# A change to a kernel

A Trainium2 kernel in Tile. Each change is traced through the code before it is run; then its result is given, and at the end why.

## The inputs

From the reference program:

~~~python
D_MODEL = 1024
BATCH = 1
SEQ = 256
DEPTH = 4
DEC_BATCH = 8
DEC_SEQ = 4
PAST_LEN = 2048
PAGE_SIZE = 128
N_MIXERS = 3
N_S5_LAYERS = (DEPTH + 2) // 3
N_LRU_LAYERS = (DEPTH + 1) // 3
N_GDN_LAYERS = DEPTH // 3
RMS_EPS = 1e-6
L2_EPS = 1e-6
S5_WIDTH = D_MODEL
S5_GROUP_CH = 16
S5_GROUPS = S5_WIDTH // S5_GROUP_CH
S5_STATE = 64
S5_SCAN_CHUNK = 128
LRU_BLOCK = 128
LRU_WIDTH = (4 * D_MODEL // 3) // LRU_BLOCK * LRU_BLOCK
LRU_BLOCKS = LRU_WIDTH // LRU_BLOCK
LRU_C = 8.0
CONV_WIDTH = 4
GDN_DK = 128
GDN_DV = 128
GDN_HEADS = D_MODEL // 128
GDN_KEY_DIM = GDN_HEADS * GDN_DK
GDN_VAL_DIM = GDN_HEADS * GDN_DV
GDN_CONV_DIM = 2 * GDN_KEY_DIM + GDN_VAL_DIM
GDN_PROJ_DIM = GDN_CONV_DIM + GDN_VAL_DIM + 2 * GDN_HEADS
GDN_CHUNK = 64
FFN_HIDDEN = ((8 * D_MODEL // 3 + 127) // 128) * 128
FFN_CONV_WIDTH = 3
kernel_name = 'hybrid_s5_rglru_gdn_convffn_step'
~~~

The reference program's inputs, by name, type and shape:

~~~text
x_prompt: float32 [1, 256, 1024]
x_sample: float32 [8, 4, 1024]
state_s5_re: float32 [2, 8, 64, 64]
state_s5_im: float32 [2, 8, 64, 64]
state_lru: float32 [1, 8, 1280]
state_lru_conv: float32 [1, 8, 3, 1280]
state_gdn: float32 [1, 8, 8, 128, 128]
state_gdn_conv: float32 [1, 8, 3, 3072]
state_ffn_conv: float32 [4, 8, 2, 5632]
norm_mix: float32 [4, 1024]
norm_ffn: float32 [4, 1024]
norm_final: float32 [1024]
s5_w_in: float32 [2, 1024, 1024]
s5_a_re: float32 [2, 64, 64]
s5_a_im: float32 [2, 64, 64]
s5_log_dt: float32 [2, 64]
s5_b_re: float32 [2, 64, 64, 16]
s5_b_im: float32 [2, 64, 64, 16]
s5_c_re: float32 [2, 64, 16, 64]
s5_c_im: float32 [2, 64, 16, 64]
s5_d: float32 [2, 1024]
s5_w_glu: float32 [2, 1024, 2048]
lru_w_in: float32 [1, 1024, 2560]
lru_conv_w: float32 [1, 4, 1280]
lru_conv_b: float32 [1, 1280]
lru_w_gate_a: float32 [1, 10, 128, 128]
lru_b_gate_a: float32 [1, 1280]
lru_w_gate_x: float32 [1, 10, 128, 128]
lru_b_gate_x: float32 [1, 1280]
lru_lambda: float32 [1, 1280]
lru_w_out: float32 [1, 1280, 1024]
gdn_w_in: float32 [1, 1024, 4112]
gdn_conv_w: float32 [1, 4, 3072]
gdn_a_log: float32 [1, 8]
gdn_dt_bias: float32 [1, 8]
gdn_norm: float32 [1, 128]
gdn_w_out: float32 [1, 1024, 1024]
ffn_w_up: float32 [4, 1024, 5632]
ffn_conv_w: float32 [4, 3, 5632]
ffn_conv_b: float32 [4, 5632]
ffn_w_down: float32 [4, 2816, 1024]
~~~

## The kernel

This version passes the check below. Parts that the changes do not touch are left out, as marked.

~~~python
import math
from contextlib import ExitStack
from types import SimpleNamespace
import numpy as np
import concourse.bass as bass
from concourse import mybir
F32 = mybir.dt.float32
F32R = mybir.dt.float32r
I32 = mybir.dt.int32
AF = mybir.ActivationFunctionType
ALU = mybir.AluOpType
PSUM = bass.MemoryType.PSUM
P = 128
D = 1024
KD = D // P
NB, NT = 8, 4
NS = NB * NT
SEQ = 256
T = NS + SEQ
# ... lines 20 to 22 left out
KL = LW // P
# ... lines 24 to 33 left out
OE, CE = 0, 'a'
# ... lines 35 to 52 left out
def hinted(gen, hint, n=1):
    for i, _ in enumerate(gen):
        if i % n == n - 1:
            yield hint
# ... lines 57 to 71 left out
SEEN = {
# ... lines 73 to 78 left out
class Trace:
# ... lines 80 to 82 left out
    def region(t):
        (step, n), *rest = t.ap
        p, o = divmod(t.offset, step)
        return p, p + n, o, o + 1 + sum((c - 1) * s for s, c in rest)
    def free(self, kind, writes, reads):
        at = 0.0
        for ts, w in ((writes, True), (reads, False)):
# ... lines 90 to 97 stand in the diff
            for t in ts:
                r = self.region(t)
                a, b, c, d = r
                old = self.tiles.setdefault(self.place.get(t.name, t.name), [])
                if w:
                    old[:] = [o for o in old if not (a <= o[0][0] and o[0][1] <= b and c <= o[0][2] and o[0][3] <= d)]
                else:
                    old[:] = [o for o in old if o[1] or o[0] != r or o[2] != kind]
                old.append((r, w, kind, end))
# ... lines 107 to 110 left out
class Eng:
    BASE = {"v": (68.0, 1.042), "a": (98.0, 0.833), "g": (150.0, 2.25)}
    POINTER = {"v": 60.0, "a": 160.0}
    def __init__(self, net, real, kind):
        self.net, self.real, self.kind, self.t = net, real, kind, 0.0
        self.cols, self.table, self.through = {}, (), [0.0] * 16
    def price(self, n, name=""):
        base, per = self.BASE[self.kind]
# ... lines 119 to 127 left out
    def end(self, n, name="", shared=True):
        c = self.price(n, name)
        return self.net.gap(self.kind, max(self.t, self.net.now), c, shared) + c
    def product(self, name, w, x, at, free):
# ... lines 132 to 138 left out
        at = at or (0, 0)
# ... lines 140 to 143 left out
        end = start + 3.0 + c * rate
# ... lines 145 to 148 left out
        for p in part:
            self.through[p] = end
        self.t = start + (c * n / 16 + 50.0) * rate if n < 16 else end
        return end
# ... lines 153 to 155 left out
    def __getattr__(self, name):
        f = getattr(self.real, name)
        def call(*a, **k):
            out = k["out"] if "out" in k else a[0]
            n = math.prod(out.shape[1:])
            args = [b for b in (*a, *k.values()) if hasattr(b, "ap")]
            writes = [b for b in args if b is out or b is k.get("accum_out")]
            reads = [b for b in args if not any(b is w for w in writes)]
            free = self.net.trace.free(self.kind, writes, reads)
            if self.kind == "pe":
                end = self.product(name, a[1], a[2], k.get("tile_position"), free)
            else:
                fn = a[2] if len(a) > 2 else None
                if self.kind == "a" and any(fn in s for s in SETS) and fn not in self.table:
                    self.t += 1283.0
                    self.table = next(s for s in SETS if fn in s)
                c = self.price(n, name)
# ... lines 173 to 179 stand in the diff
                end = self.t = start + c
                if shared:
                    self.net.locks[self.kind].append((start, end))
            self.net.trace.note(self.kind, writes, reads, end)
            self.net.booked(end)
            return f(*a, **k)
        return call
class Parts:
    def __init__(self, n):
        self.n, self.tiles = n, {}
    def put(self, i, t):
        self.tiles[i] = t
    def __getitem__(self, key):
        _, k, o = key
        return self.tiles[k // self.n][:, k % self.n, o]
class Ring:
    def __init__(self, net, tiles):
        self.net, self.free, self.line, self.kept = net, [(0.0, t) for t in tiles], [], []
    def ready(self, n=1):
        return sum(at <= self.net.now for at, _ in self.free) >= n
    def pop(self):
        self.free.sort(key=lambda f: f[0])
        return self.free.pop(0)[1]
    def get(self, n=1, first=False):
        me = [self.net.rank - 100 * first]
        at = sum(o[0] <= me[0] for o in self.line)
        self.line.insert(at, me)
        while self.line[0] is not me or not self.ready(n):
            yield
        self.line.pop(0)
        t = [self.pop() for _ in range(n)]
        return t if n > 1 else t[0]
    def withdraw(self, tiles):
        self.kept, self.aside = [id(t) for t in tiles], []
        free, self.free = self.free, []
        self.free = [f for f in free if id(f[1]) not in self.kept]
# ... lines 216 to 218 left out
        self.kept = []
    def put(self, *tiles):
        for t in tiles:
            (self.aside if id(t) in self.kept else self.free).append((self.net.fin, t))
class Net:
    def __init__(self, ctx, tc, a, o):
        self.ctx, self.tc, self.a, self.o = ctx, tc, a, o
# ... lines 226 to 232 left out
        self.count, self.idled, self.fin, self.spare, self.slack, self.rank, self.bias = 0, 0, 0.0, 2, {9: 1000.0}, 0, 0.0
        self.marks = {}
        self.warm = []
        self.trace = Trace()
        self.tasks = []
# ... lines 238 to 245 left out
        psum = ctx.enter_context(tc.tile_pool(name="ps", bufs=1, space=PSUM))
        self.banks = Ring(self, [psum.tile([P, 512], F32, name=f"ps{i}") for i in range(4)])
        self.more = None
# ... lines 249 to 251 left out
        self.ident = c.tile([P, P], F32, name="ident")
        self.busy = c.tile([P, P], F32R, name="busy")
        self.ones = self.busy.bitcast(F32)
        G = self.g
# ... lines 256 to 262 left out
        self.xs = ctx.enter_context(tc.tile_pool(name="xs", bufs=1))
# ... lines 264 to 271 left out
        self.more = ExitStack()
# ... lines 273 to 278 left out
    def dma(self, out, in_):
        w, r = ([t] if t.space != bass.MemoryType.DRAM else [] for t in (out, in_))
        self.dget = max(self.dget, self.trace.free("d", w, r), self.now) + 475.0
        self.dput = max(self.dput, self.dget + 100.0) + math.prod(out.shape) * 4 / 360.0
        self.trace.note("d", w, r, self.dput + 1500.0)
        self.sync.dma_start(out, in_)
        return self.dput + 1500.0
    def load(self, key, *pairs):
        self.marks[key] = max([self.dma(t, self.a[n] if isinstance(n, str) else n) for t, n in pairs])
    def bounce(self, scr, src, dst):
        self.fin = self.dma(scr, src)
        yield
        for b in range(4):
            at = self.dma(dst[32 * b : 32 * b + 32], scr[:, b].rearrange("(a c) n -> c a n", c=32))
        self.fin = at
        yield
    @property
    def now(self):
        return self.pe.t
    def gap(self, kind, at, c, shared):
        if not shared or kind == "a":
            return at
        other = self.locks["g" if kind == "v" else "v"]
        other[:] = [l for l in other if l[1] > self.now - 5000.0]
        for a, b in sorted(other):
            if a < at + c and at < b:
                at = b
        return at
    def booked(self, t):
        self.count += 1
        self.fin = max(self.fin, t + LAT)
    def mark(self, *keys):
        for k in keys:
            self.marks[k] = self.fin
    def marked(self, *keys):
        return all(self.marks.get(k, math.inf) <= self.now for k in keys)
    def after(self, *keys):
        while not self.marked(*keys):
            yield
    def spawn(self, gen, at=0.0, rank=None):
        rank = self.rank if rank is None else rank
        self.tasks.append(SimpleNamespace(gen=gen, ready=max(at, self.fin, self.now + LAT), rank=rank))
        self.tasks.sort(key=lambda t: t.rank)
# ... lines 322 to 328 stand in the diff
            )
        for t in list(self.tasks):
            if t.ready > self.now or max(self.v.t, self.act.t - 500.0) > self.now + self.slack.get(int(t.rank), math.inf):
                continue
            self.fin, self.rank = self.now, t.rank
            try:
                hint = next(t.gen)
            except StopIteration:
                self.tasks.remove(t)
            else:
                t.ready = self.fin if hint is None else hint.t - LAT
        self.fin, self.rank = self.now, 0
    def idle(self):
        n = self.count
        self.tick()
        if self.count == n:
            self.pe.t += 50.0
            self.idled += 1
            assert self.idled < 20000, [where(t.gen) for t in self.tasks]
        else:
            self.idled = 0
    def drain(self):
        while self.tasks:
            self.idle()
    def best(self, n, kinds="vg", name="", shared=True):
        return min(
            (e for e in (self.act, self.v, self.g) if e.kind in kinds),
            key=lambda e: e.end(n, name, shared) - (self.bias if e is self.g else 0.0),
        )
    def copy(self, out, in_, kinds="va"):
        e = self.best(math.prod(out.shape[1:]), kinds, "tensor_copy", in_.space != PSUM)
        if e is self.act:
            e.activation(out, in_, AF.Copy)
        else:
            e.tensor_copy(out, in_)
    def copies(self, pairs, kinds="vag"):
        e = self.best(len(pairs) * math.prod(pairs[0][0].shape[1:]), kinds)
        for out, in_ in pairs:
# ... lines 367 to 372 stand in the diff
        e = self.best(n * k, kinds.replace("a", ""))
        if "a" in kinds and A.end(0) + n * A.price(k) < e.end(n * k):
            for i in range(n):
                A.activation(out[:, i], in_[:, i], AF.Copy, scale=s[:, i : i + 1])
        else:
            e.tensor_tensor(out, in_, bc(s, k), op=ALU.mult)
    def ring(self, pool, shape, name, n=2, dt=F32):
        return Ring(self, [pool.tile(shape, dt, name=f"{name}{i}") for i in range(n)])
    def plan(self, name, ms, k):
        for m in ms:
            for k0, k1 in ksplit(k):
                self.units.append((name, m, k0, k1))
# ... lines 385 to 387 left out
    def freed(self, u):
        return (self.over if self.whole(u) else self.cutl) > u
    def width(self, u):
        return (self.units[u][3] - self.units[u][2]) * P
    def ahead(self):
        n = len(self.units)
        V, G, A = self.v, self.g, self.act
# ... lines 395 to 442 left out
    def gemm(self, name, ms, nk, rh, rl, ready=None):
        sp = ksplit(nk)
        jobs, out = [], []
        for m in ms:
            while len(self.banks.free) <= self.spare or not self.banks.ready():
                self.idle()
            bank = self.banks.pop()
            out.append(bank)
            jobs.append([bank[:, :T], 0])
            for ks in sp:
                w = self.take(name, m, ks)
                late = []
# ... lines 455 to 471 left out
        self.over = self.used
        self.fin = self.now
        return out
    def part(self, job, w, i, k, nk, rh, rl, late=None):
        o = slice(i * P, (i + 1) * P)
        (hi, lo), ps, n, mm = w, job[0], job[1], self.pe.matmul
# ... lines 478 to 483 left out
        if late is not None and n in (0, nk - 1):
# ... lines 485 to 487 left out
    def norm_tile(self, m, gi):
        A = self.act
# ... lines 490 to 515 left out
        V, w = self.v, self.work
        i = w.tile(shape, I32, name="rsi", tag=tag + "i")
        V.tensor_single_scalar(i, v.bitcast(I32), 1, op=ALU.arith_shift_right)
# ... lines 519 to 529 left out
        V, w = self.v, self.work
        yield from self.after(("n", gi, KD - 2), ("n", gi, KD - 1))
        ps = yield from self.banks.get()
# ... lines 533 to 551 left out
        ps = yield from self.banks.get()
# ... lines 553 to 573 left out
        V = self.v
        V.tensor_tensor(ds, four(ps), four(self.rstd), op=ALU.mult)
        V.tensor_tensor(dp, ps[:, NS:T], self.rstd[:, NS:], op=ALU.mult)
        self.banks.put(ps)
    def split(self, hi, lo, src, ring=None):
# ... lines 579 to 581 left out
    def ffn(self, li, gi, beside=()):
        tc, V, G, A = self.tc, self.v, self.g, self.act
        H = 2
# ... lines 585 to 587 left out
        with ExitStack() as es:
# ... lines 589 to 604 left out
            def up(half, m, ps):
# ... lines 606 to 627 left out
                pr = yield from prs.get()
# ... lines 629 to 653 left out
        V = self.v
        def t(n, dt=F32):
            return pool.tile(list(x.shape), dt, name=n, tag=f"{tag}{n}", bufs=1)
# ... lines 657 to 661 left out
        V.tensor_single_scalar(s, kf.bitcast(I32), 23, op=ALU.logical_shift_left)
# ... lines 663 to 669 left out
        V.scalar_tensor_tensor(p, p, 1.0, s.bitcast(F32), op0=ALU.add, op1=ALU.mult)
        yield
    def horner_ops(self, p, z, c):
        V = self.v
# ... lines 674 to 679 left out
        V = self.v
        def t(n):
            return pool.tile(list(z.shape), F32, name=n, tag=tag + n, bufs=1)
# ... lines 683 to 686 left out
        V.tensor_tensor(n, n, z, op=ALU.min)
# ... lines 688 to 691 left out
        V = self.v
# ... lines 693 to 696 left out
        V.tensor_tensor(s, s, y, op=ALU.mult)
        yield
        V.tensor_tensor(q, s, s, op=ALU.mult)
        yield
        yield from self.horner_ops(p, q, [2.0 / k for k in range(19, 1, -2)])
        V.scalar_tensor_tensor(p, p, 2.0, s, op0=ALU.add, op1=ALU.mult)
        yield
        V.tensor_tensor(p, p, m, op=ALU.add)
        yield
    def lru(self, gi):
        tc, V, G, A = self.tc, self.v, self.g, self.act
        g0 = 2
        H = 3
# ... lines 710 to 713 left out
        with ExitStack() as es:
# ... lines 715 to 718 left out
            par, hist, h0 = ct("par", [P, KL, 8]), ct("hist", [P, KL, NB * H]), ct("h0", [P, KL, NB])
# ... lines 720 to 809 left out
            def gate(m, ps):
# ... lines 811 to 816 left out
                pr = yield from prs.get()
# ... lines 818 to 845 left out
            while not self.marked("lf"):
                self.idle()
# ... lines 848 to 853 left out
    def cmul(self, o, x, y, a, b):
        V = self.v
        sh = list(x.shape)
        V.tensor_tensor(a, x, y[:, 0].unsqueeze(1).to_broadcast(sh), op=ALU.mult)
        V.tensor_tensor(b, x, y[:, 1].unsqueeze(1).to_broadcast(sh), op=ALU.mult)
        yield
# ... lines 860 to 878 stand in the diff
            den, u1, u2, ca, cb = t("den"), *(c.tile([P, 2, Q], F32, name=x) for x in ("u1", "u2", "ca", "cb"))
            u1r, u1i = u1[:, 0], u1[:, 1]
            t2, t3, am = t("t2"), t("t3"), t("am")
# ... lines 882 to 891 left out
            def radius():
                V.tensor_tensor(t0, are, dt, op=ALU.mult)
                yield
                yield from self.exp_ops(rho, t0, c, "x1")
                V.tensor_tensor(s.rho4, rho, rho, op=ALU.mult)
                yield
                V.tensor_tensor(s.rho4, s.rho4, s.rho4, op=ALU.mult)
# ... lines 899 to 960 left out
        def unit(m, a, b):
# ... lines 962 to 967 left out
            V.tensor_tensor(m, m, b.unsqueeze(1).to_broadcast([P, 2, Q]), op=ALU.mult)
            yield
        def double(q0, q1, k, a, b):
            e = ee[:, :, q0:q1, :]
            return self.cmul(
                e[:, :, :, k : 2 * k], e[:, :, :, :k], e[:, :, :, k - 1 : k].to_broadcast([P, 2, q1 - q0, k]), a, b
            )
        def few():
            a, b = (x.rearrange("p i (q k) -> p i q k", q=Q) for x in spare)
            yield from self.after(("se", li))
            for k in (1, 2, 4, 8, 16):
                if k in (1, 4, 16):
                    yield from unit(ee[:, :, :, k - 1], a[:, :, :, 0], b[:, 0, :, 0])
                if k < 16:
                    yield from double(0, Q, k, a[:, :, :, :k], b[:, :, :, :k])
            self.mark(("s16", li))
        def many(ranges):
            a, b = (x.rearrange("p i (q k) -> p i q k", q=8) for x in spare)
            yield from self.after(("s16", li))
            for q0 in ranges:
# ... lines 988 to 995 stand in the diff
        g0 = 2 * li
        j = li // 3
        Q = 32
        L = 4
        NCK = T // L
        NP = SEQ // L
        with ExitStack() as es:
            s = tables
            c = es.enter_context(tc.tile_pool(name="s5c", bufs=1))
            def ct(n, shape, dt=F32):
                return c.tile(shape, dt, name=n)
            def phases(t):
                return t.rearrange("p (n k) -> p k n", k=L)
            X = [P, 2, 4, NP]
            gh, gl = ct("gh", [P, KD, T], F32R), ct("gl", [P, KD, T], F32R)
            h0, fin = ct("h0", [P, 2, Q, NB]), ct("fin", [P, 2, Q, NB + 1])
            dr = es.enter_context(tc.tile_pool(name="s5d", bufs=1, space=bass.MemoryType.DRAM))
            scr = [dr.tile([P, 4, NCK], F32, name=f"scr{i}") for i in range(3)]
            srcs = self.ring(c, [P, 2, 2, 4, 32], "src", 2)
            cis = self.ring(c, [P, 3, 4, 32], "ci", 2)
            dd, unit = ct("dd", [P, KD]), ct("unit", [P, 32])
            wts = self.ring(c, [P, 7 * 32], "wt")
            cas = self.ring(c, [P, 2, 4, L, 32], "ca")
            vxs = self.ring(c, [P, 2, 4, L, 32], "vx")
            sss = self.ring(c, [P, 2, 4, NCK + 1], "ss")
            vts = self.ring(c, [P, 4, 2, P], "vt")
            tts = self.ring(c, [P, L, 4, 32], "tt", 4)
            rrs = self.ring(c, [P, 4, NCK], "rr", 4)
            us = self.ring(c, [P, L, NCK], "u")
            gs = self.ring(c, [P, T], "g")
            pas = self.ring(c, [P, 2, 4, L, 16], "pa", 3)
            oas = self.ring(c, [P, 2, 4, L, 16], "oa")
            xs = self.ring(c, X, "x", 4)
            zs = self.ring(c, X, "z", 1)
            r4s = self.ring(c, X, "r4", 1)
            twos = Ring(self, [])
            more = self.xs.tile([P, KD * T], F32, name="sx", tag="xl")
            rrs.free += [(0.0, more[:, T * n : T * n + T].rearrange("p (q n) -> p q n", q=4)) for n in range(4)]
            vts.free.append((0.0, more[:, 4 * T : 4 * T + 1024].rearrange("p (q i n) -> p q i n", q=4, i=2)))
            def doubles():
# ... lines 1036 to 1046 stand in the diff
            src = {}
# ... lines 1048 to 1068 stand in the diff
                G.memset(w[:, P:], 0.0)
            for q in range(4):
                G.tensor_copy(unit[32 * q : 32 * q + 32, :], self.ident[32 * q : 32 * q + 32, 32 * q : 32 * q + 32])
            self.load(("sh", li), (h0, f"s5_h0{j}"))
            HALF = [(slice(64 * g, 64 * g + 64), slice(16 * g, 16 * g + 16)) for g in (0, 1)]
            S = [P, 2, 4, L, 16]
            def co(x, m):
# ... lines 1076 to 1097 stand in the diff
                pas.put(pa)
                yield
                yield from self.after(("sc", li, m))
                A.activation(ci[:, 2], ci[:, 1], AF.Copy, scale=-1.0)
                yield
                ps = yield from self.banks.get()
                for q in range(4):
                    for i in range(2):
                        PE.matmul(
                            ps[32 * q : 32 * q + 32, :P], ci[:, 2 * i, q], v[:, i, q].rearrange("p t c -> p (t c)"),
                            start=i == 0, stop=i == 1, tile_position=(0, 32 * q),
# ... lines 1109 to 1116 stand in the diff
                for r in range(2):
                    ps = yield from self.banks.get()
                    for q in range(2):
                        for i in range(2):
                            o = P * (2 * q + i)
                            PE.transpose(ps[:, o : o + P], v[:, i, 2 * r + q].rearrange("p t c -> p (t c)"), self.ident)
                    yield
                    self.copy(vt[:, 2 * r : 2 * r + 2].rearrange("p q i n -> p (q i n)"), ps, CE)
                    self.banks.put(ps)
                vxs.put(v)
                preps[m] = vt
                self.mark(("sv", li, m))
                tt = near[m] = yield from tts.get()
                ps = yield from self.banks.get()
                for k in range(L):
                    PE.transpose(ps[:, P * k : P * k + P], w[:, 32 * (3 - k) : 32 * (3 - k) + P], self.ident)
                wts.put(w)
                yield
                self.copy(tt.rearrange("p k q c -> p (k q c)"), ps, CE)
                self.banks.put(ps)
                self.mark(("st", li, m))
# ... lines 1138 to 1155 stand in the diff
                        self.copy(cam[h, i, :, :, o], oa[h, i], "a")
# ... lines 1157 to 1163 stand in the diff
                yield from self.normed(g0)
                u = yield from us.get()
                V.tensor_tensor(u, phases(ps[:, :T]), phases(self.rstd), op=ALU.mult)
                self.banks.put(ps)
# ... lines 1168 to 1174 left out
                pv = bk[:, :, : 4 * NCK].rearrange("p i (q n) -> p i q n", q=4)
                for i in range(2):
                    for q in range(4):
                        PE.matmul(pv[:, i, q, :], vt[:, q, i, :], rr[:, q, :], start=True, stop=True)
                vts.put(vt)
                yield
                yield from self.after(("sr", li, m))
                e_r, e_i = (e[:, q0:q1, :].unsqueeze(1).to_broadcast(X) for e in (s.er, s.ei))
# ... lines 1183 to 1195 stand in the diff
                def f(a):
                    return a.rearrange("p i q n -> p (i q n)")
                V.tensor_tensor_scan(f(y), f(r4), f(x), 0.0, op0=ALU.mult, op1=ALU.add)
                r4s.put(r4)
                yield
                z = yield from zs.get()
                self.tt(x, y, e_r, ALU.mult)
                self.tt(z, y, e_i, ALU.mult)
# ... lines 1204 to 1218 stand in the diff
                    for i in range(3):
                        for q in range(4):
                            o = py[32 * q : 32 * q + 32, k * NCK : (k + 1) * NCK]
                            lhs, rhs = (cam[:, i, q, k, :], ssm[:, i, q, :NCK]) if i < 2 else (tt[:h, k, q, :], rr[:h, q, :])
                            PE.matmul(o, lhs, rhs, start=i == 0, stop=i == 2, tile_position=(0, 32 * q))
                rrs.put(rr)
                tts.put(tt)
                sss.put(ssm)
                cas.put(cam)
# ... lines 1228 to 1235 left out
            def finals():
                yield from self.after(*(("sy", li, m) for m in range(KD)))
                F2 = [P, 2, Q, NB]
                def view(t):
                    return t.rearrange("p i q t c -> p i (q t c)").rearrange("p i (q n) -> p i q n", q=Q)
                pa, pb = yield from pas.get(2)
                a, b = view(pa), view(pb)
                for o, p in ((a, s.pr), (b, s.pi)):
                    self.tt(o, h0, p[:, :, 3].unsqueeze(1).unsqueeze(3).to_broadcast(F2), ALU.mult)
                yield
                self.tt(a[:, 0], a[:, 0], b[:, 1], ALU.subtract)
                self.tt(a[:, 1], a[:, 1], b[:, 0], ALU.add)
                yield
                self.tt(fin[:, :, :, :NB], fin[:, :, :, :NB], a, ALU.add)
                pas.put(pa, pb)
                yield
                self.dma(self.o["s5_st"][j], fin)
                self.mark(("sz", li))
            def glu(m, pv, pg):
# ... lines 1255 to 1258 left out
                V.tensor_tensor(sg, sg, pv[:, :T], op=ALU.mult)
                self.banks.put(pv)
                yield
                self.tt(phases(self.x[:, m, :]), phases(self.x[:, m, :]), sg.rearrange("p (k n) -> p k n", k=L), ALU.add)
                gs.put(sg)
                yield
# ... lines 1265 to 1271 stand in the diff
            self.spawn(loading())
            self.slack = {8: SS[0], 9: SS[1]}
            for m in range(KD):
                self.spawn(prep(m), rank=SR[1] + m / 10 if m > 1 else 0)
# ... lines 1276 to 1279 left out
            for m, ps in enumerate(self.gemm(f"s5_in{j}", range(start), KD, self.xh, self.xl, self.xready(g0))):
                job(m, ps)
            for m in range(start, KD):
# ... lines 1283 to 1287 left out
                while m >= TH and not self.marked(("s2", li, m - TH)):
                    self.idle()
                job(m, *self.gemm(f"s5_in{j}", [m], KD, self.xh, self.xl))
# ... lines 1291 to 1297 stand in the diff
            self.spawn(finals())
            self.slack, self.bias = {9: 1000.0}, 0.0
            self.fresh(gi)
            for m in range(KD):
                while len(pss) < 2:
                    pss += self.gemm(f"s5_glu{j}", [2 * m + len(pss)], KD, gh, gl)
                self.spawn(glu(m, pss.pop(0), pss.pop(0)))
            while not self.marked(("sz", li), ("su", li)):
                self.idle()
# ... lines 1307 to 1314 left out
    def gdn(self, gi):
        tc, V, G, A, PE = self.tc, self.v, self.g, self.act, self.pe
        NH, NTL = 8, 16
        H = 3
# ... lines 1319 to 1321 left out
        with ExitStack() as es:
# ... lines 1323 to 1336 left out
            at, ats = ct("at", [P, NTL, P]), ct("ats", [P, 2, NS])
# ... lines 1338 to 1341 left out
            sk, ss, ssq = (ct(n, [P, 2, NH]) for n in ("sk", "ss", "ssq"))
# ... lines 1343 to 1345 left out
            pk, pb = ct("pk", [P, 7, 2]), ct("pb", [P, 2])
# ... lines 1347 to 1349 left out
            ea, ex, ee, sk3 = ct("ea", [P, NH]), ct("ex", [P, 56]), ct("ee", [P, 56]), ct("sk3", S3)
# ... lines 1351 to 1856 left out
            def sample(hg):
# ... lines 1858 to 1886 left out
                st = yield from sts.get()
# ... lines 1888 to 1896 left out
                src = r
                for n in range(3):
# ... lines 1899 to 1906 left out
                    src = x
# ... lines 1908 to 1938 left out
            def output(hg, st):
                qs, x, _ = (st[:, n] for n in range(3))
# ... lines 1941 to 2022 left out
    def start(self, gi=0):
        self.fresh(gi)
        self.dma(self.gains, self.a["gains"])
        for h in range(0, KD, 4):
            at = self.dma(self.x[:, h : h + 4, :], self.a["x"][:, h : h + 4, :])
# ... lines 2028 to 2030 left out
    def final(self):
        V, PE = self.v, self.pe
# ... lines 2033 to 2072 left out
def layout(i):
# ... lines 2074 to 2096 left out
    for j in range(2):
        def st(v):
# ... lines 2099 to 2154 left out
def build(tc, a, o, layers=("s0", "f0", "l1", "f1", "g2", "f2", "s3", "f3")):
    with ExitStack() as ctx:
        ctx.enter_context(tc.manual_schedule())
        net = Net(ctx, tc, a, o)
        for l in layers:
            i = int(l[1])
            if l[0] == "f":
                net.plan(f"ffn_up{i}", range(2 * KF), KD)
                net.plan(f"ffn_down{i}", range(KD), KF)
            elif l[0] == "l":
                net.plan("lru_in", range(2 * KL), KD)
                net.plan("lru_out", range(KD), KL)
            elif l[0] == "s":
                net.plan(f"s5_in{i // 3}", range(KD), KD)
                net.plan(f"s5_glu{i // 3}", range(2 * KD), KD)
            elif l[0] == "g":
                net.plan("gdn_in", net.gdn_order(), KD)
                net.plan("gdn_out", range(KD), KD)
        gis = [2 * int(l[1]) + (l[0] == "f") for l in layers] + [8]
        tabs = {}
# ... lines 2175 to 2184 stand in the diff
                        net.spawn(t, rank=r)
                if n == 0:
                    net.start(gis[0])
                net.s5(i, gis[n + 1], tabs[i])
                held.close()
# ... lines 2190 to 2197 stand in the diff
                    net.gdn(gis[n + 1])
        net.final()
def states(r, n):
    s = r[:, : NB * n].reshape(-1, NB, n).transpose(1, 2, 0)
    return np.ascontiguousarray(r[:, NB * n :].T[None]), np.ascontiguousarray(s)
def unlayout(r):
    def flat(v):
        return v.transpose(1, 0, 2).reshape(-1, v.shape[2])
# ... lines 2206 to 2234 left out
~~~

## The check

Each version is built for the chip and then run in the instruction-level simulator with its race detector on. The run must end, and the outputs must be finite and agree with the reference within bounds. A version can fail by a data race, a semaphore race, a deadlock, NaN or inf, wrong values, a read of memory that it has not written, or a refusal by the build. The simulator fills memory that was never written with NaN and refuses most reads of bytes that still belong to an earlier tile. Tile gives a tile its slot at its first write; tiles of one tag take their slots in the order in which the code first writes them, while other ready work may be reordered; a deadlock over slots is found when the kernel is built.

## Change 1, to the kernel above

~~~diff
--- before.py
+++ after.py
@@ -90,8 +90,12 @@
             for t in ts:
                 a, b, c, d = self.region(t)
                 for (e, f, g, h), wrote, by, end in self.tiles.get(self.place.get(t.name, t.name), ()):
-                    if (w or wrote) and end + SEEN[by][kind] > at and a < f and e < b and c < h and g < d:
-                        at = end + SEEN[by][kind]
+                    late = end + SEEN[by][kind]
+                    if t.space == PSUM and by != kind:
+                        if late > at and c // 512 <= (h - 1) // 512 and g // 512 <= (d - 1) // 512:
+                            at = late
+                    elif (w or wrote) and late > at and a < f and e < b and c < h and g < d:
+                        at = late
         return at
     def note(self, kind, writes, reads, end):
         for ts, w in ((reads, False), (writes, True)):
@@ -173,7 +177,7 @@
                 if self.kind in "va" and n > 1 and any(math.prod(b.shape[1:]) == 1 for b in reads):
                     c += self.POINTER[self.kind]
                 streams = sum(b.space != PSUM and math.prod(b.shape[1:]) > 1 for b in reads)
-                shared = self.kind == "g" and streams > 0 or self.kind == "v" and (
+                shared = self.kind == "g" and (streams > 0 or name == "memset") or self.kind == "v" and (
                     streams > 1 or streams == 1 and name in SINGLE and out.space != PSUM
                 )
                 start = self.net.gap(self.kind, max(self.t, free), c, shared)
@@ -322,7 +326,10 @@
     def tick(self):
         self.ahead()
         while self.warm and self.pe.cool():
-            bank, alone = self.warm[-1]
+            at = [w for w in self.warm if self.trace.free("pe", [w[0]], []) <= self.now]
+            if not at:
+                break
+            bank, alone = at[-1]
             self.pe.matmul(
                 bank[:, T:].rearrange("p (a c) -> p a c", a=2), self.busy,
                 self.busy[:, : 256 - T // 2].unsqueeze(1).to_broadcast([P, 2, 256 - T // 2]), start=alone, stop=alone,
@@ -367,6 +374,12 @@
             self.copy(out, in_, e.kind)
     def tt(self, out, a, b, op):
         self.best(math.prod(out.shape[1:])).tensor_tensor(out, a, b, op=op)
+    def zero(self, t):
+        n = len(t.shape) - 1
+        a = self.ident[:, :1]
+        for _ in range(n - 1):
+            a = a.unsqueeze(2)
+        self.act.activation(t, a.to_broadcast(list(t.shape)), AF.Copy, scale=0.0)
     def scale(self, out, in_, s, kinds="va"):
         n, k = out.shape[1:]
         A = self.act
@@ -860,19 +873,22 @@
         V.tensor_tensor(o[:, 0], a[:, 0], b[:, 1], op=ALU.subtract)
         V.tensor_tensor(o[:, 1], a[:, 1], b[:, 0], op=ALU.add)
         yield
-    def s5_tables(self, li, es):
+    def s5_tiles(self, c):
+        s = SimpleNamespace(kept={})
+        s.ee, s.five, s.rho4 = (c.tile([P, *k], F32, name=n) for n, k in (("ee", (2, 32, 64)), ("five", (5, 32, 4)), ("rho4", (32,))))
+        s.pp, s.ff, s.npi = s.five[:, 0:2], s.five[:, 2:4], s.five[:, 4]
+        (s.er, s.ei), (s.pr, s.pi), (s.fr, s.fi) = ((z[:, 0], z[:, 1]) for z in (s.ee, s.pp, s.ff))
+        return s
+    def s5_tables(self, li, es, far=None):
         V = self.v
         j, Q, L = li // 3, 32, 4
         c = es.enter_context(self.tc.tile_pool(name=f"s5t{j}", bufs=1))
-        s = SimpleNamespace()
-        def t(n, k=None):
-            return c.tile([P, Q] if k is None else [P, Q, k], F32, name=n)
+        s = self.s5_tiles(c)
+        ee, pp, ff = s.ee, s.pp, s.ff
+        def t(n):
+            return c.tile([P, Q], F32, name=n)
         sc = c.tile([P, 3, Q], F32, name="sc")
         self.load(("ss", li), (sc, f"s5_sc{j}"))
-        ee, pp, ff = (c.tile([P, 2, Q, k], F32, name=n) for n, k in (("ee", 64), ("pp", L), ("ff", L)))
-        (s.er, s.ei), (s.pr, s.pi), (s.fr, s.fi) = ((z[:, 0], z[:, 1]) for z in (ee, pp, ff))
-        s.npi = t("npi", L)
-        s.rho4 = t("rho4")
         def scalars():
             are, aim = sc[:, 0, :], sc[:, 1, :]
             dt, rho, t0, t1, ang, n, z, sn, cs = (t(x) for x in ("dt", "rho", "t0", "t1", "ang", "n", "z", "sn", "cs"))
@@ -988,8 +1004,83 @@
                 for k in (16, 32):
                     yield from double(q0, q0 + 8, k, a[:, :, :, :k], b[:, :, :, :k])
                 self.mark(("sr", li, q0 // 4), ("sr", li, q0 // 4 + 1))
+                if far:
+                    yield
+                    if not q0:
+                        yield from self.after(("sp", li))
+                        self.dma(far.five, s.five)
+                        self.dma(far.rho4, s.rho4)
+                    self.fin = self.dma(far.ee[q0 // 8], ee[:, :, q0 : q0 + 8, :])
+                    self.mark(("sk", li, q0 // 8))
         s.tasks = [hinted(scalars(), V, 3), hinted(few(), V, 3)]
         s.tasks += [hinted(many(range(0, Q, 8)), V, 3)]
+        return s
+    def s5_far(self, pool):
+        def t(n, k):
+            return pool.tile([P, *k], F32, name=n)
+        return SimpleNamespace(
+            ee=[t(f"fe{n}", (2, 8, 64)) for n in range(4)], five=t("f5", (5, 32, 4)), rho4=t("f4", (32,)),
+            mats=[[t(f"{n}{m}", (512,)) for m in range(KD)] for n in ("fp", "fo")],
+        )
+    def s5_again(self, li, es, far, short):
+        j = li // 3
+        s = self.s5_tiles(es.enter_context(self.tc.tile_pool(name=f"s5u{j}", bufs=1)))
+        c = short.enter_context(self.tc.tile_pool(name=f"s5v{j}", bufs=1))
+        srcs, pas = self.ring(c, [P, 2, 2, 4, 32], "src", 2), self.ring(c, [P, 2, 4, 4, 16], "pa", 4)
+        s.done = s.over = False
+        def back():
+            for k in ("sf", "sp", "sr"):
+                for key in [x for x in self.marks if x[0] == k and x[1] == li]:
+                    del self.marks[key]
+            self.load(("sf", li), (s.five, far.five), (s.rho4, far.rho4))
+            self.marks["sp", li] = self.marks["sf", li]
+            yield
+            for n in range(4):
+                yield from self.after(("sm", n + 2))
+                self.load(("sr", li, 2 * n), (s.ee[:, :, 8 * n : 8 * n + 8, :], far.ee[n]))
+                self.marks["sr", li, 2 * n + 1] = self.marks["sr", li, 2 * n]
+                yield
+        def mats():
+            S = [P, 2, 4, 4, 16]
+            def co(x, m):
+                return x[:, 4 * m : 4 * m + 4, :].unsqueeze(1).unsqueeze(4).to_broadcast(S)
+            got = {}
+            def fetch(n):
+                got[n] = srcs.pop()
+                self.load(("sl", li, n), (got[n], self.a[f"s5_bc{j}"][:, 2 * n : 2 * n + 2]))
+            fetch(0)
+            fetch(1)
+            yield from self.after(("sf", li))
+            for m in range(KD):
+                yield from self.after(("sl", li, m // 2))
+                t = got[m // 2][:, m % 2]
+                for i, (a, b) in enumerate(((s.fr, s.fi), (s.pr, s.npi))):
+                    if s.done:
+                        s.over = True
+                        return
+                    src = t[:, :, :, 16 * i : 16 * i + 16].unsqueeze(3).to_broadcast(S)
+                    pa, pb = yield from pas.get(2)
+                    self.tt(pa, co(a, m), src, ALU.mult)
+                    self.tt(pb, co(b, m), src, ALU.mult)
+                    yield
+                    if i:
+                        self.tt(pa[:, 0], pa[:, 0], pb[:, 1], ALU.add)
+                        self.tt(pa[:, 1], pb[:, 0], pa[:, 1], ALU.subtract)
+                    else:
+                        self.tt(pa[:, 0], pa[:, 0], pb[:, 1], ALU.subtract)
+                        self.tt(pa[:, 1], pa[:, 1], pb[:, 0], ALU.add)
+                    pas.put(pb)
+                    yield
+                    self.fin = self.dma(far.mats[i][m], pa.rearrange("p i q t c -> p (i q t c)"))
+                    pas.put(pa)
+                    s.kept[i, m] = far.mats[i][m]
+                    self.mark(("sm", m))
+                srcs.free.append((self.fin, got[m // 2])) if m % 2 else None
+                if m % 2 and m // 2 + 2 < KD // 2:
+                    yield from self.after(("sm", m))
+                    fetch(m // 2 + 2)
+            s.over = True
+        s.tasks = [back(), hinted(mats(), self.v, 1)]
         return s
     def s5(self, li, gi, tables=None):
         tc, V, G, A, PE = self.tc, self.v, self.g, self.act, self.pe
@@ -1036,11 +1127,11 @@
                 yield from self.banks.withdraw(self.others[0])
                 big, small = self.extra((PRS, [P, 2, 512]), (4 - 2 * PRS, [P, 512]))
                 twos.put(*big)
-                self.warm.insert(0, (big[0][:, 1], True))
+                self.warm[:0] = [(big[0][:, i], True) for i in range(2)]
                 self.banks.put(*small)
                 yield from self.after(*(("s2", li, m) for m in range(KD)))
                 yield from twos.get(PRS)
-                del self.warm[0]
+                del self.warm[:2]
                 if small:
                     yield from self.banks.withdraw(small)
                 self.banks.put(*self.extra((4, [P, 512]))[0])
@@ -1048,21 +1139,24 @@
             self.load(("sd", li), (dd, f"s5_d{j}"))
             def loads(n):
                 t = yield from srcs.get()
-                src[n] = [t, 2]
+                src[n] = [t, 0.5 * sum((i, 2 * n + b) not in s.kept for i in range(2) for b in range(2))]
                 self.load(("sl", li, n), (t, self.a[f"s5_bc{j}"][:, 2 * n : 2 * n + 2]))
             def source(m):
                 t = src[m // 2][0][:, m % 2]
                 return t[:, :, :, 0:16], t[:, :, :, 16:32]
+            need = [n for n in range(KD // 2) if not all((i, 2 * n + b) in s.kept for i in range(2) for b in range(2))]
             def used(m):
                 t = src[m // 2]
                 t[1] -= 0.5
                 if not t[1]:
                     srcs.put(t[0])
             for _, v in vxs.free + cas.free:
-                G.memset(v, 0.0)
+                self.zero(v.rearrange("p i q t c -> p (i q t c)"))
+            for _, r in r4s.free:
+                G.memset(r[:, :, :, 0], 0.0)
             for _, v in sss.free:
                 G.memset(v[:, :, :, NB], 0.0)
-            for n in (0, 1):
+            for n in need[:2]:
                 for _ in loads(n):
                     pass
             for _, w in wts.free:
@@ -1076,22 +1170,32 @@
                 return x[:, 4 * m : 4 * m + 4, :].unsqueeze(1).unsqueeze(4).to_broadcast(S)
             def mat(x):
                 return x.unsqueeze(3).to_broadcast(S)
+            def f4(x):
+                return x.rearrange("p i q t c -> p (i q t c)")
             preps, near, outs = {}, {}, {}
             def prep(m):
-                yield from self.after(("sf", li), ("sl", li, m // 2), ("sd", li))
-                bb = source(m)[0]
+                yield from self.after(("sf", li), ("sd", li))
+                if (0, m) not in s.kept:
+                    yield from self.after(("sl", li, m // 2))
+                    bb = source(m)[0]
                 ci = yield from cis.get()
                 self.load(("sc", li, m), (ci[:, 0:2], self.a[f"s5_cp{j}"][:, :, 4 * m : 4 * m + 4, :]))
-                pa, pb = yield from pas.get(2)
-                self.tt(pa, co(s.fr, m), mat(bb), ALU.mult)
-                self.tt(pb, co(s.fi, m), mat(bb), ALU.mult)
-                used(m)
-                yield
-                v = yield from vxs.get()
-                self.tt(pa[:, 0], pa[:, 0], pb[:, 1], ALU.subtract)
-                self.tt(pa[:, 1], pa[:, 1], pb[:, 0], ALU.add)
-                pas.put(pb)
-                yield
+                if (0, m) in s.kept:
+                    pa = yield from pas.get()
+                    self.load(("sn", li, m), (f4(pa), s.kept[0, m]))
+                    yield from self.after(("sn", li, m))
+                    v = yield from vxs.get()
+                else:
+                    pa, pb = yield from pas.get(2)
+                    self.tt(pa, co(s.fr, m), mat(bb), ALU.mult)
+                    self.tt(pb, co(s.fi, m), mat(bb), ALU.mult)
+                    used(m)
+                    yield
+                    v = yield from vxs.get()
+                    self.tt(pa[:, 0], pa[:, 0], pb[:, 1], ALU.subtract)
+                    self.tt(pa[:, 1], pa[:, 1], pb[:, 0], ALU.add)
+                    pas.put(pb)
+                    yield
                 for i in range(2):
                     for h, o in HALF:
                         self.copy(v[h, i, :, :, o], pa[h, i], "a")
@@ -1109,8 +1213,8 @@
                         )
                 yield
                 w = yield from wts.get()
+                A.activation(w[:, :96], ps[:, :96], AF.Copy)
                 V.scalar_tensor_tensor(w[:, 96:P], unit, dd[:, m : m + 1], ps[:, 96:P], op0=ALU.mult, op1=ALU.add)
-                self.copy(w[:, :96], ps[:, :96])
                 self.banks.put(ps)
                 cis.put(ci)
                 vt = yield from vts.get()
@@ -1138,18 +1242,24 @@
             def OUTE(o, a, b, op):
                 (G.tensor_tensor(o, a, b, op=op) if OE else self.tt(o, a, b, op))
             def out(m):
-                yield from self.after(("sp", li), ("sl", li, m // 2))
-                cb = source(m)[1]
-                oa = yield from oas.get()
-                pa = yield from pas.get()
-                OUTE(oa, co(s.pr, m), mat(cb), ALU.mult)
-                OUTE(pa, co(s.npi, m), mat(cb), ALU.mult)
-                used(m)
-                yield
-                OUTE(oa[:, 0], oa[:, 0], pa[:, 1], ALU.add)
-                OUTE(oa[:, 1], pa[:, 0], oa[:, 1], ALU.subtract)
-                pas.put(pa)
-                yield
+                yield from self.after(("sp", li))
+                if (1, m) in s.kept:
+                    oa = yield from oas.get()
+                    self.load(("so", li, m), (f4(oa), s.kept[1, m]))
+                    yield from self.after(("so", li, m))
+                else:
+                    yield from self.after(("sl", li, m // 2))
+                    cb = source(m)[1]
+                    oa = yield from oas.get()
+                    pa = yield from pas.get()
+                    OUTE(oa, co(s.pr, m), mat(cb), ALU.mult)
+                    OUTE(pa, co(s.npi, m), mat(cb), ALU.mult)
+                    used(m)
+                    yield
+                    OUTE(oa[:, 0], oa[:, 0], pa[:, 1], ALU.add)
+                    OUTE(oa[:, 1], pa[:, 0], oa[:, 1], ALU.subtract)
+                    pas.put(pa)
+                    yield
                 cam = yield from cas.get()
                 for i in range(2):
                     for h, o in HALF:
@@ -1157,7 +1267,7 @@
                 oas.put(oa)
                 yield
                 outs[m] = cam
-                self.mark(("so", li, m))
+                self.mark(("sO", li, m))
             def chain(m, ps):
                 q0 = 4 * m
                 q1 = q0 + 4
@@ -1183,13 +1293,13 @@
                 x, y = yield from xs.get(2)
                 for o, e in ((x, e_r), (y, e_i)):
                     V.tensor_tensor(o, pv[:, :, :, NB:], e, op=ALU.mult)
-                A.activation(fin[:, :, q0:q1, :NB], pv[:, :, :, :NB], AF.Copy)
+                V.tensor_copy(fin[:, :, q0:q1, :NB], pv[:, :, :, :NB])
                 twos.put(bk)
                 self.mark(("s2", li, m))
                 r4 = yield from r4s.get()
-                A.activation(r4, s.rho4[:, q0:q1].unsqueeze(1).unsqueeze(3).to_broadcast(X), AF.Copy)
-                yield
-                G.memset(r4[:, :, :, 0], 0.0)
+                rho = s.rho4[:, q0:q1].unsqueeze(1).unsqueeze(3)
+                A.activation(r4[:, :, :, 1:], rho.to_broadcast([P, 2, 4, NP - 1]), AF.Copy)
+                yield
                 self.tt(x[:, 0], x[:, 0], y[:, 1], ALU.add)
                 self.tt(x[:, 1], x[:, 1], y[:, 0], ALU.subtract)
                 yield
@@ -1204,15 +1314,15 @@
                 yield
                 ssm = yield from sss.get()
                 yield from self.after(("sh", li))
-                G.tensor_copy(ssm[:, :, :, 0:NB], h0[:, :, q0:q1, :])
+                self.copy(ssm[:, :, :, 0:NB], h0[:, :, q0:q1, :], CE)
                 self.tt(ssm[:, 0, :, NB + 1 :], x[:, 0], z[:, 1], ALU.subtract)
                 self.tt(ssm[:, 1, :, NB + 1 :], x[:, 1], z[:, 0], ALU.add)
                 xs.put(x, y)
                 zs.put(z)
                 yield
-                yield from self.after(("so", li, m), ("st", li, m))
+                yield from self.after(("sO", li, m), ("st", li, m))
                 cam, tt = outs[m], near[m]
-                G.tensor_copy(fin[:, :, q0:q1, NB], ssm[:, :, :, NCK])
+                self.copy(fin[:, :, q0:q1, NB], ssm[:, :, :, NCK], CE)
                 py = yield from self.banks.get()
                 for k in range(L):
                     h = 32 * (k + 1)
@@ -1265,7 +1375,7 @@
                 yield from self.norm_tile(m, gi)
                 self.mark(("su", li))
             def loading():
-                for n in range(2, KD // 2):
+                for n in need[2:]:
                     yield from loads(n)
             self.spawn(self.norm_rstd(g0), rank=-1)
             self.spare, self.bias = 1, BI
@@ -1291,7 +1401,7 @@
             more = self.xs.tile([P, KD * T], F32, name="sx", tag="xh")
             cas.free.append((0.0, more[:, :1024].rearrange("p (i q k c) -> p i q k c", i=2, q=4, k=L)))
             vts.free.append((0.0, more[:, 1024:2048].rearrange("p (q i n) -> p q i n", q=4, i=2)))
-            G.memset(cas.free[-1][1], 0.0)
+            self.zero(more[:, :1024])
             while not self.marked(*(("sv", li, m) for m in range(GW))):
                 self.idle()
             pss = self.gemm(f"s5_glu{j}", range(GN), KD, gh, gl, lambda k: self.marked(("sy", li, k)))
@@ -2175,10 +2285,11 @@
         def tables(i, es):
             tabs[i] = net.s5_tables(i, es)
             return tabs[i].tasks
-        held = ExitStack()
+        held, far = ExitStack(), None
+        if "s3" in layers[1:] and "f1" in layers and "f2" in layers:
+            far = net.s5_far(ctx.enter_context(tc.tile_pool(name="far", bufs=1, space=bass.MemoryType.DRAM)))
         for n, l in enumerate(layers):
             i = int(l[1])
-            early = l == "f2" and "s3" in layers[n + 1 : n + 2]
             if l[0] == "s":
                 if i not in tabs:
                     for t, r in zip(tables(i, held), (0, *TR)):
@@ -2190,8 +2301,21 @@
             else:
                 if n == 0:
                     net.start(gis[0])
-                if l[0] == "f":
-                    net.ffn(i, gis[n + 1], tables(3, held) if early else ())
+                if far and l == "f1":
+                    with ExitStack() as es:
+                        s = net.s5_tables(3, es, far)
+                        net.ffn(i, gis[n + 1], s.tasks)
+                        while not all(("sk", 3, k) in net.marks for k in range(4)):
+                            net.idle()
+                elif far and l == "f2":
+                    with ExitStack() as es:
+                        tabs[3] = net.s5_again(3, held, far, es)
+                        net.ffn(i, gis[n + 1], tabs[3].tasks)
+                        tabs[3].done = True
+                        while not (tabs[3].over and all(("sr", 3, k) in net.marks for k in range(KD))):
+                            net.idle()
+                elif l[0] == "f":
+                    net.ffn(i, gis[n + 1])
                 elif l[0] == "l":
                     net.lru(gis[n + 1])
                 else:
~~~

### Trace

**Step 1. Hunks in order.**
- `Trace.free`: cross-engine PSUM timing becomes bank-wide (`// 512`). `shared` now covers GpSimd memset.
- `tick`: a warm bank is picked only if free by the model.
- `zero`: new; an ACT Copy of `ident[:, :1]`, broadcast, `scale=0.0`.
- `s5_tiles`: `five` [P,5,32,4] replaces `pp`, `ff`, `npi`. Table tasks may also copy to DRAM.
- `s5_far`, `s5_again`: DRAM tiles, reload, and matrices precomputed during `f2`.
- `doubles`: two warm banks instead of one.
- `s5`: `need`, fractional counts, `zero`, one-time `r4` memset, kept loads in `prep` and `out`, mark `so` split into `so`/`sO`, some copies moved to ACT or Vector.
- `build`: tables in `f1`, reload in `f2`.

**Step 2. The timing model.** `free` returns only a number, so it moves emission order and not semaphores. In `tick` an empty `at` breaks the loop, so it cannot spin. The warm list holds objects accepted by `bank[:, T:]`, and tiles already pass through `region` as operands.

**Step 3. Warm banks.** Does a warm matmul damage `pv`? T = 288, so the warm output is columns 288..511: 2 × (256 − 144) = 224. NCK = 72, so `pv[:, i]` fills columns 0..287 of bank i. A `start=True` warm matmul clears the bank's written bits, which the Trainium skill's PSUM page warns breaks an open group. Every `pv` product is `start=True, stop=True`, so no group is open there, and bits are cleared rather than data. `del self.warm[:2]` follows `twos.get(PRS)` and matches the two inserted entries, provided hidden code inserts nothing in front.

**Step 4. `zero`.** For `vxs` and `cas`, the flattened shape is [P,1024], n = 1, with no unsqueeze; [P,1] broadcasts to 1024. An identity value is 0 or 1, and times 0.0 it gives 0. ACT may read and write SBUF. The extra `more[:, :1024]` is exactly the third `cas` buffer. Where `ident` is first written is left out, but `s5` already copies from it near the same place. Off-diagonal halves of v and cam are never written later: the copies use HALF only. This closes.

**Step 5. `r4`.** The ring has one tile. The memset writes element 0 of each run before any chain, and ACT then writes `[:, :, :, 1:]` with NP − 1 = 63. The source [P,1,4,1] broadcasts to [P,2,4,63]. The scan reads `r4` and writes `y`, so zeros survive eight chains. All 64 positions are written before the first scan.

**Step 6. Tables in `f1`.** `s.five[:, 0:2]` is [P,2,32,4], `[:, 4]` is [P,32,4], and `rho4` is [P,32]: the same shapes as before. `t` lost its second parameter; calls in the hidden part cannot be checked. `self.dma(far.five, s.five)` waits for `("sp", li)`, yet `ff` belongs to `sf`. Can `ff` be unwritten? The order of those marks is left out. The copy happens after `s16` and after the first group's two doublings, six further yields, so the scalar task has probably ended. It remains a risk, not a finding. The four `ee` pieces cover q 0..7, 8..15, 16..23, 24..31, and `build` idles until `sk` 0..3 exist before the pool closes.

**Step 7. Reload marks.** Stale `sf`, `sp`, `sr` for layer 3 exist after `f1`. Could `mats` pass `after(("sf", li))` before the reload? `back` deletes them on its first run, before any yield, and is first in `s.tasks`. `spawn` sorts stably by rank; with ranks not decreasing, `back` goes first. It then sets `sf` to the DMA's modelled end. Ranks inside `ffn` are left out. Emission order has the load ahead of the reads in that case, and Tile orders the tile accesses.

**Step 8. `mats` by hand.** m=0: source 0; i=0 uses `fr`, `fi` with columns 0:16; i=1 uses `pr`, `npi` with 16:32. For i=1 the ops are pa0+pb1 and pb0−pa1, equal to `OUTE`. For i=0 they equal `prep`. Each writes 2·4·4·16 = 512 elements, the size of `far.mats[i][m]`. m=1: source 0 returns and source 2 is fetched after `sm 1`; `pop` finds it. m=3 fetches source 3; m=5 and m=7 fetch nothing. `pas` holds four: two taken, both returned each time.

**Step 9. Early stop.** `back` waits for `sm` 2, 3, 4, 5. If `done` cut `mats` before m=5, `build` would idle to its assertion. The `f2` feed-forward has 44 up tiles over 8 inputs and 8 down tiles over 22, with hi/lo products, well over a hundred microseconds; if `mats` runs beside all of it, sixteen short products with DMAs of a few microseconds should fit. Probable close, not certain.

**Step 10. Stale `sl` marks.** Suppose `mats` stops at m=6, i=0. Sources 0..3 were fetched, and `need = [3]`, loaded at once. In general fetched but unfinished sources are at most two, `m//2` and `m//2+1`, and `need[:2]` reloads just those before `prep` runs. Hence `src[m // 2]` exists. Counts: with only (0,6) kept, 0.5 × 3 = 1.5, and three `used` calls reach 0. With nothing kept it is 2, as before.

**Step 11. Kept loads.** `load` into `f4(pa)` reads a DRAM tile written by an earlier DMA. The Trainium skill's DMA page says a shared queue does not order such a pair and a completion wait is required; the far pool's tiles are tracked, so Tile emits it. The stage copies use `pa`/`oa` after `sn`/`so`. `chain` now waits for `sO`, which `out` marks after `outs[m] = cam`; the printed wait was renamed with it.

**Step 12. Space and legality.** During `f2`: ee 16384 + five 2560 + rho4 128 = 19072 bytes, src 4096, pa 8192, in all 31360 per partition. The old tables held about 19 KiB plus spares and scratch, so growth is small; the total cannot be formed. `held` opens before `es`, so `s5v` closes with `s5u` left below. New PSUM reads are by ACT and Vector only; SBUF copies on ACT are legal.

**Step 13. Weighing.** No printed line gives a certain fault. The riskiest access is the reload of `s.five` and its use in `mats`: `self.load(("sf", li), (s.five, far.five), ...)` after mark deletion closes it, given the task order. Remaining doubts are the unseen `sp`/`sf` order and ranks, then the wait on `sm`, then space. The forecast is a pass.

Verdict before the run: it passes the check (chance of passing: 77 in 100).

### Result

The version passed the check.

## Why change 1 passed

A near version deadlocked:

~~~text
DeadlockException: Deadlock detected!
  line 2353, in kernel: with tile.TileContext(nc) as tc:
~~~

From that version to this one:

~~~diff
--- before.py
+++ after.py
@@ -1028,5 +1028,5 @@
         c = short.enter_context(self.tc.tile_pool(name=f"s5v{j}", bufs=1))
         srcs, pas = self.ring(c, [P, 2, 2, 4, 32], "src", 2), self.ring(c, [P, 2, 4, 4, 16], "pa", 4)
-        s.done = False
+        s.done = s.over = False
         def back():
             for k in ("sf", "sp", "sr"):
@@ -1057,4 +1057,5 @@
                 for i, (a, b) in enumerate(((s.fr, s.fi), (s.pr, s.npi))):
                     if s.done:
+                        s.over = True
                         return
                     src = t[:, :, :, 16 * i : 16 * i + 16].unsqueeze(3).to_broadcast(S)
@@ -1079,4 +1080,5 @@
                     yield from self.after(("sm", m))
                     fetch(m // 2 + 2)
+            s.over = True
         s.tasks = [back(), hinted(mats(), self.v, 1)]
         return s
@@ -2311,5 +2313,5 @@
                         net.ffn(i, gis[n + 1], tabs[3].tasks)
                         tabs[3].done = True
-                        while not all(("sr", 3, k) in net.marks for k in range(KD)):
+                        while not (tabs[3].over and all(("sr", 3, k) in net.marks for k in range(KD))):
                             net.idle()
                 elif l[0] == "f":
~~~

The riskiest point is the end of `f2`. `mats` works in `srcs` and `pas`, taken from pool `s5v`, which closes with `es`, while its generator stays in `net.tasks` until it finishes.

`back` marks the last `sr` pair after `("sm", 5)`, so the `sr` marks can all exist while m = 6 or 7 is unfinished. `s.done` is tested only at the start of an (m, i) trip. A task suspended at one of that trip's later yields would resume inside `s5`, emitting `tt` or `dma` on `s5v` tiles after the pool closed and its space was open to `s5c`.

The near version waited only for `sr` and ended in `DeadlockException: Deadlock detected!`. Likely, a release waited for an access emitted behind the instructions that needed the space; the message names no pair, only the `TileContext` line. The differing lines do nothing but set `s.over` on both exits and wait for `tabs[3].over`. So no `mats` instruction on those tiles follows the close.

The deciding rule, that a pool stays open until its last user has emitted where a later access would stand behind the instructions that need its space, comes from the code and from the near run. A build-time deadlock gives no program, so nothing reached a chip.

The trace in hindsight. The forecast was right, but the line that decides was never examined. Step 9 asked only whether stopping before m = 5 would idle for ever; step 12 noted that `s5v` closes, without asking whether `mats` could still be suspended; `tabs[3].over` appears in no step. Step 13 ranked the mark reload as riskiest instead.

Step 6 is false: "six further yields". `cmul` prints two yields, so two doublings give four, and the one under `if far:` makes five.

Step 7 rested on unseen task ranks, step 6 on the unseen order of `sf` and `sp`, step 9 on a guessed duration. The pass settles, for this build, the space doubt and the doubt that `("sm", 5)` might never come.

To carry over. When a background generator uses tiles from a scoped pool, check that the code leaving the scope waits for the generator's own end, on every exit path, and not merely for marks that another task sets earlier.
